# A change to a kernel

A Trainium2 kernel in Tile for eight cores. Each change is traced through the code before it is run; then its result is given, and at the end why.

## The inputs

From the reference program:

~~~python
D_MODEL = 1024
BATCH = 1
SEQ = 512
DEPTH = 2
GRID_W = 64
CTX_LEN = 256
HEAD_DIM = 64
N_Q_HEADS = 8
N_KV_HEADS = 2
Q_PER_KV = N_Q_HEADS // N_KV_HEADS
ATTN_WIDTH = N_Q_HEADS * HEAD_DIM
KV_WIDTH = N_KV_HEADS * HEAD_DIM
WINDOW = 128
BLOCK = 128
ROPE_BASE = 10000.0
POOL_WINDOWS = (2, 4, 8, 16)
POOL_GROUP = 64
POOL_WIDTH = POOL_GROUP * len(POOL_WINDOWS)
CONV_WIDTH = 256
CONV_K = 31
N_BRANCH = 3
SPLIT_POOL = POOL_WIDTH
SPLIT_Q = SPLIT_POOL + ATTN_WIDTH
SPLIT_K = SPLIT_Q + KV_WIDTH
SPLIT_V = SPLIT_K + KV_WIDTH
SPLIT_CONV = SPLIT_V + 2 * CONV_WIDTH
IN_WIDTH = SPLIT_CONV + N_BRANCH * D_MODEL
D_FF = 4 * D_MODEL
ALPHA = (2 * DEPTH) ** 0.25
BETA = (8 * DEPTH) ** -0.25
LN_EPS = 1e-5
NEG = -1e30
kernel_name = "hybrid_pool_swa_conformer_deepnorm_dit"
_drawn_inputs = setup_float32
def setup_float32(seed: int = 0) -> dict:
    key = jax.random.key(0)
    ks = jax.random.split(key, 32)
    f = jnp.float32
    D = D_MODEL
    def nrm(k, shape, s):
        return jax.random.normal(k, shape, f) * s
    return {
        "x": nrm(ks[0], (BATCH, SEQ, D), 1.0),
        "c": nrm(ks[1], (BATCH, D), 1.0),
        "ctx": nrm(ks[2], (BATCH, CTX_LEN, D), 1.0),
        "c_ctx": nrm(ks[3], (D,), 1.0),
        "w_mod": nrm(ks[4], (DEPTH, D, 6 * D), 0.5 * D ** -0.5),
        "b_mod": nrm(ks[5], (DEPTH, 6 * D), 0.02),
        "w_in": nrm(ks[6], (DEPTH, D, IN_WIDTH), D ** -0.5),
        "b_in": nrm(ks[7], (DEPTH, IN_WIDTH), 0.02),
        "pool_w": nrm(ks[8], (DEPTH, len(POOL_WINDOWS), POOL_GROUP, POOL_GROUP), POOL_GROUP ** -0.5),
        "pool_scale": 1.0 + nrm(ks[9], (DEPTH, POOL_WIDTH), 0.02),
        "w_pool_out": nrm(ks[10], (DEPTH, POOL_WIDTH, D), POOL_WIDTH ** -0.5),
        "attn_sink": nrm(ks[11], (DEPTH, N_Q_HEADS), 0.5),
        "w_attn_out": nrm(ks[12], (DEPTH, ATTN_WIDTH, D), ATTN_WIDTH ** -0.5),
        "conv_w": nrm(ks[13], (DEPTH, CONV_K, CONV_WIDTH), CONV_K ** -0.5),
        "conv_b": nrm(ks[14], (DEPTH, CONV_WIDTH), 0.02),
        "conv_ln_g": 1.0 + nrm(ks[15], (DEPTH, CONV_WIDTH), 0.02),
        "conv_ln_b": nrm(ks[16], (DEPTH, CONV_WIDTH), 0.02),
        "w_conv_out": nrm(ks[17], (DEPTH, CONV_WIDTH, D), CONV_WIDTH ** -0.5),
        "w_out": nrm(ks[18], (DEPTH, D, D), BETA * D ** -0.5),
        "ln1_g": 1.0 + nrm(ks[19], (DEPTH, D), 0.02),
        "ln1_b": nrm(ks[20], (DEPTH, D), 0.02),
        "w_mlp1": nrm(ks[21], (DEPTH, D, D_FF), D ** -0.5),
        "b_mlp1": nrm(ks[22], (DEPTH, D_FF), 0.02),
        "w_mlp2": nrm(ks[23], (DEPTH, D_FF, D), BETA * D_FF ** -0.5),
        "b_mlp2": nrm(ks[24], (DEPTH, D), 0.02),
        "ln2_g": 1.0 + nrm(ks[25], (DEPTH, D), 0.02),
        "ln2_b": nrm(ks[26], (DEPTH, D), 0.02),
    }
def setup_float32(seed=0):
    import zlib
    import numpy as np
    out = dict(_drawn_inputs(seed))
    spreads = {}
    factors = {'ctx': 8.0,
     'c_ctx': 4.197,
     'b_mod': 3.352,
     'b_in': 8.0,
     'pool_scale': 8.0,
     'attn_sink': 8.0,
     'w_attn_out': 2.76,
     'conv_b': 8.0,
     'conv_ln_g': 8.0,
     'conv_ln_b': 8.0,
     'b_mlp1': 8.0,
     'b_mlp2': 8.0}
    for name, (base, spread) in spreads.items():
        noise = np.random.default_rng([zlib.crc32(name.encode()), seed]).standard_normal(out[name].shape)
        drawn = base * np.exp(spread * noise) if base else spread * noise
        out[name] = __import__('jax').numpy.asarray(drawn.astype(out[name].dtype))
    for name, factor in factors.items():
        out[name] = (out[name] * factor).astype(out[name].dtype)
    return out
def setup_inputs():
    return {k: jnp.asarray(v).astype(jnp.bfloat16) for k, v in setup_float32(0).items()}
~~~

## The kernel

This version passes the check below. Parts that the changes do not touch are left out, as marked.

~~~python
import ml_dtypes
import numpy as np
from concourse import bass, mybir
BF = mybir.dt.bfloat16
F32 = mybir.dt.float32
AF = mybir.ActivationFunctionType
ALU = mybir.AluOpType
AX = mybir.AxisListType
RG = [list(range(8))]
ALPHA = 4.0 ** 0.25
EPS = 1e-5
NEG = -1e30
NG = 3
T = 256
f = 32
CTX = 2
NWARM = 7
def input_shard_spec():
    m = ("core_a", "core_b", "hbm")
    return {
        "w_mod": (None, m, None),
        "ctx": (None, m, None),
        "c": (None, m),
        "c_ctx": (m,),
        "w_mlp1": (None, None, m),
        "b_mlp1": (None, m),
        "w_mlp2": (None, m, None),
    }
def _tables():
    bf = ml_dtypes.bfloat16
    a = np.arange(128)
    ident = np.eye(128, dtype=np.float32)
    up = np.where(a[:, None] < a[None, :], NEG, 0.0).astype(np.float32)
    lo = np.where(a[:, None] > a[None, :], NEG, 0.0).astype(np.float32)
    swap = np.zeros((128, 128), np.float32)
    swap[a, a ^ 16] = 1.0
    mi = (a[:, None] % 64 == np.arange(64)[None, :]).astype(np.float32)
    gm = (a[:, None] // 32 == np.arange(4)[None, :]).astype(np.float32)
    blk = 0.25 * (a[:, None] % 32 == a[None, :] % 32)
    cb = np.concatenate([ident, up, lo, swap, mi, gm, blk], axis=1).astype(bf)
    t = np.arange(512)
    inv = 10000.0 ** (-np.arange(16, dtype=np.float64) / 16)
    d = np.arange(64)
    pos = np.where(d[:, None] < 32, (t // 64)[None, :], (t % 64)[None, :])
    ang = pos * inv[d % 16][:, None]
    sgn = np.where((d % 32) < 16, 1.0, -1.0)[:, None]
# ... lines 47 to 49 left out
    icnt = np.zeros((8, 768), np.float32)
# ... lines 51 to 60 left out
    return cb, rope, icnt, taps.reshape(8, 32).astype(bf)
def v1(n):
    return .06 + n / 960
def v2(n):
    return .065 + n / 1920
def sc(n):
    return .095 + n / 1200
class Tok:
    __slots__ = ("t",)
    def __init__(self, t=0.0):
        self.t = t
class Ev:
    def __init__(self):
        self.tok = None
    def set(self, tok):
        self.tok = tok
TICK = 3.4133
T0 = 19.9
KINDS = ("qkv", "conv", "dwconv", "attn", "gates", "convnorm", "pool", "phase2", "mlp", "phase4")
PRIO = {}
for _k, _a, _b in (
        ("qkv", (-13.8, -11.1, -20.5), (114.8, 122.6, 124.4)),
        ("conv", (-1.8, 9.2, 38.7), (156.2, 93.2, 215.3)),
        ("dwconv", (0.3, 75.0, 54.7), (36.7, 152.3, 193.9)),
        ("attn", (-1.5, 67.3, 94.2), (28.1, 28.9, -11.2)),
        ("gates", (18.1, 34.9, 97.2), (95.8, 178.8, -4.2)),
        ("convnorm", (-4.9, 4.6, 59.9), (73.7, 53.7, 117.7)),
        ("pool", (36.4, 36.9, 90.8), (90.3, 11.7, 199.9)),
        ("phase2", (52.4, -5.4, -2.5), (54.2, 128.9, 159.3)),
        ("mlp", (69.4, 13.6, 103.4), (137.6, 7.1, -5.4)),
        ("phase4", (-8.1, 22.5, 3.0), (115.8, 199.2, 20.7)),
# ... lines 92 to 94 left out
BIAS = 0.001
PRIO_X = {"modB": 36.4, "late": 58.5, "w0": 79.9, "w1": 106.9}
ORDER = [0, 1, 2]
LAT = {"PE": 0.2, "V": 0.14, "S": 0.16, "CD": 0.38, "D": 1.9, "P": 0.2}
class Sched:
    def __init__(self, banks):
        self.free_at = {"PE": 0.0, "V": 0.0, "S": 0.0, "D": 0.0, "P": 0.0}
        self.banks = [0.0] * banks
        self.threads = []
        self.n = 0
        self.cols = {}
        self.hot = {}
    def rate(self, i):
        if self.cols.get(i - 1, 0.0) < 3060:
            self.hot[i] = 0
            return 0.5
        self.hot[i] = self.hot.get(i - 1, 0) + 1
        return 1.0 if self.hot[i] == 1 else 0.8125
    def pe(self, t, work):
        while work > 1e-6:
            i = int(t / TICK + 1e-9)
            r = self.rate(i)
            w = min(work, ((i + 1) * TICK - t) * r)
            self.cols[i] = self.cols.get(i, 0.0) + w * 2200
            work -= w
            t = t + w / r + 1e-7
        return t
    def add(self, gen, prio):
        self.n += 1
        th = [prio, self.n, gen, None]
        self.threads.append(th)
        self.step(th, None)
    def step(self, th, val):
        try:
            th[3] = th[2].send(val)
        except StopIteration:
            th[3] = None
            self.threads.remove(th)
    def est(self, th):
# ... lines 134 to 149 left out
        return t
    def free(self, tok):
        self.banks.append(tok.t)
    def run(self):
# ... lines 154 to 187 left out
def kernel(tc, ins, outs):
# ... lines 189 to 191 left out
    cb_d = nc.inline_tensor(cb_np, name="tab_cb")
# ... lines 193 to 198 left out
    E = mybir.EngineType
# ... lines 200 to 203 left out
def _emit(tc, nc, ins, out, wp, ap, tp, pp, pid, gpid, cb_d, rope_d, icnt_d, taps_d):
    V, S, PE, dma, gdma = nc.vector, nc.scalar, nc.tensor, nc.sync.dma_start, nc.gpsimd.dma_start
    sch = Sched(8)
    last_pe = [None]
    def mm(*a, **k):
        last_pe[0] = PE.matmul(*a, **k)
    def psum(dt=F32):
        n = 512 if dt == F32 else 1024
        t_ = pp.tile([128, n], dt, name="ps_f" if dt == F32 else "ps_b", tag="ps")
        return t_
    x = ins["x"][0]
    xt = ap.tile([96, 1024], BF, name="xt", tag="ff0")
    dma(out=xt[0:64, :], in_=x.rearrange("(g s) d -> g s d", g=2)[:, bass.ds(pid * 32, 32), :])
    sdma = S.dma_start
    c2 = wp.tile([2, 128], BF, name="c2")
# ... lines 219 to 221 left out
    cb = wp.tile([128, 708], BF, name="cb")
    sdma(out=cb[:, 0:128], in_=cb_d[:, 0:128])
    cb_rest = lambda: dma(out=cb[:, 128:708], in_=cb_d[:, 128:708])
    ident, mup, mlo, swap, mi = cb[:, 0:128], cb[:, 128:256], cb[:, 256:384], cb[:, 384:512], cb[:, 512:576]
    wmod = {}
    def mod_pieces(l):
        t_ = wp.tile([128, 6144], BF, name=f"wmod{l}", tag="wmod")
        wmod[l] = t_
        src = ins["w_mod"][l]
        return [(lambda h=h: dma(out=t_[:, h * 1024:(h + 1) * 1024], in_=src[:, h * 1024:(h + 1) * 1024]), .79) for h in range(6)]
    def win_pieces(l):
        wi = wp.tile([128, 8, 672], BF, name=f"win{l}", tag="wmod" if l else "win0")
        win[l] = wi
        src = ins["w_in"][l].rearrange("(k p) c -> p k c", p=128)
        ps = [(0, 64, pid * 64 + 256, .73), (64, 64, (pid // 4) * 64 + 768, .73), (128, 64, (pid // 4) * 64 + 896, .73),
              (192, 32, pid * 32 + 1024, .45), (224, 32, pid * 32, .45), (256, 32, pid * 32 + 1280, .45)]
        r = [(lambda o=o, n=n, c=c: dma(out=wi[:, :, o:o + n], in_=src[:, :, bass.ds(c, n)]), d) for o, n, c, d in ps]
        for h in range(4):
            r.append((lambda h=h: dma(out=wi[:, h * 2:h * 2 + 2, 288:672], in_=src[:, h * 2:h * 2 + 2, bass.ds(pid * 384 + 1536, 384)]), 0.58))
        return r
    def wb_pieces(l):
        t_ = wp.tile([128, 8, 1024], BF, name=f"wb{l}", tag="wb")
        wb[l] = t_
        a = ins["w_attn_out"][l].rearrange("(r i p) n -> i r p n", i=4, p=16)
        c = ins["w_conv_out"][l].rearrange("(r i p) n -> i r p n", i=2, p=16)
        po = ins["w_pool_out"][l].rearrange("(k p) n -> p k n", p=128)
        r = [(lambda i=i: dma(out=t_[:, i, :], in_=a[i]), .79) for i in range(4)]
        r += [(lambda i=i: dma(out=t_[:, 4 + i, :], in_=c[i]), .79) for i in range(2)]
        r += [(lambda i=i: dma(out=t_[:, 6 + i, :], in_=po[:, i, :]), .79) for i in range(2)]
        return r
    def big_pieces(store, l, nm, src, K, n, step):
        t_ = wp.tile([128, K, n], BF, name=f"{nm}{l}", tag=nm)
        store[l] = t_
        s_ = src.rearrange("(k p) n -> p k n", p=128)
        return [(lambda h=h: dma(out=t_[:, h:h + step, :], in_=s_[:, h:h + step, :]), step * n * 256 / 334e3) for h in range(0, K, step)]
    win, wb, wo, w1, w2 = {}, {}, {}, {}, {}
    rA = wp.tile([32, 128], BF, name="rA")
    rB = wp.tile([105, 128], BF, name="rB")
    rM = wp.tile([96, 128], BF, name="rM")
# ... lines 261 to 270 left out
    skb = wp.tile([128, 2], BF, name="skb")
    taps = wp.tile([128, 2, 16], BF, name="taps")
    gfin = wp.tile([128, 256], BF, name="gfin")
    bfin = wp.tile([128, 256], BF, name="bfin")
    blk = wp.tile([128, 128], F32, name="blk")
    bd = wp.tile([128, 2, 2, 256], BF, name="bd")
    pw1 = wp.tile([128, 2, 2, 64], BF, name="pw1")
    def small_params(after):
        def gdma(**k):
            i_ = nc.gpsimd.dma_start(**k)
            tc.add_manual_dep(i_.ins, after.ins.name, mybir.DependencyInfo(mybir.DependencyClass.Sync, mybir.DependencyReason.DATA),
                              reason="after the first exchanges")
        nc.gpsimd.memset(taps[:], 0.0)
        gdma(out=skb[:], in_=ins["attn_sink"][:, bass.ds(gpid, 1)].rearrange("l o -> o l").to_broadcast([128, 2]))
        def conv_taps(l):
            for s in range(2):
                gdma(out=taps[s * 64:s * 64 + 32, l, 0:16 - s],
                     in_=ins["conv_w"][l][s:31:2, :].rearrange("t c -> c t")[bass.ds(gpid * 32, 32), :])
# ... lines 289 to 309 left out
    rope = wp.tile([128, 1024], BF, name="rope")
    icnt = wp.tile([128, 768], F32, name="icnt")
# ... lines 312 to 318 left out
        dma(out=rB[i * 16:i * 16 + 16, :], in_=ins[nm].rearrange("l (k p) -> (l k) p", p=128))
    dma(out=rB[80:88, :], in_=ins["b_mlp1"].rearrange("l (k p) -> (l k) p", p=128))
    dma(out=rB[88:92, :], in_=ins["pool_scale"].rearrange("l (k p) -> (l k) p", p=128))
    loaded = {}
    def loader():
# ... lines 324 to 333 left out
        for nm, mk, gate in plan:
            if gate:
                yield evs[gate]
            for fn, d in mk():
                tok = yield ("D", d, [])
                i_ = fn()
                if last_pe[0] is not None:
                    tc.add_manual_dep(i_.ins, last_pe[0].ins.name,
# ... lines 342 to 347 left out
    ones = wp.tile([128, 1], BF, name="ones")
    V.memset(ones[:], 1.0)
    onesD = wp.tile([128, 128], BF, name="onesD")
    V.memset(onesD[:], 1.0 / 1024)
    onesC = wp.tile([128, 128], BF, name="onesC")
    V.memset(onesC[:], 1.0 / 256)
    eps = wp.tile([128, 1], F32, name="eps")
    V.memset(eps[:], EPS)
    def bc(p8, k=8):
        return p8.unsqueeze(2).to_broadcast([128, k, f])
    def bm(pf, k=8):
        return pf.unsqueeze(1).to_broadcast([128, k, f])
    def k8(ps_):
        return ps_[:, 0:8 * f].rearrange("p (c t) -> p c t", t=f)
    cf = wp.tile([2, 128], F32, name="cf")
# ... lines 363 to 366 left out
    sc2 = wp.tile([2, 128], BF, name="sc2")
# ... lines 368 to 370 left out
    scT = wp.tile([128, 2], BF, name="scT")
    S.activation(scT[:], pst[:, 0:2], AF.Copy)
    pm0 = psum()
    def compute_mod(l, pm, c0, c1):
        for c in range(c0, c1):
            mm(pm[:, (c - c0) * 2:(c - c0) * 2 + 2], wmod[l][:, c * 128:(c + 1) * 128], scT[:], start=True, stop=True)
    def share_mod(l, pm, c0, c1):
        n = (c1 - c0) * 2
        mine = wp.tile([128, n], F32, name=f"mmine{l}{c0}")
        V.tensor_copy(mine[:], pm[:, 0:n])
        allm = ap.tile([128, 8, n], F32, name=f"mall{l}{c0}", tag=f"oam{l}{c0}")
        with tc.collective(replica_groups=RG, shared_outs=[allm[:]], sems=1, stream="mod") as cc:
            (rv,) = cc.sems
            inc = cc.remote_dma_broadcast_einops(allm[:], mine[:], remote_sem=rv, repeat="R p e -> S p R e")
            cc.wait_inc(rv, inc, acquire=[allm[:]])
        return allm
    def spread_mod(l, allm, c0, c1):
        v0, v1 = c0 // 8, c1 // 8
        m = mods[l]
        for t in range(2):
            V.tensor_reduce(m[:, t, v0:v1, :].rearrange("p v k -> p (v k)"),
                            allm[:].rearrange("p r (e t) -> p t e r", t=2)[:, t], axis=AX.X, op=ALU.add)
        V.tensor_tensor(m[:, :, v0:v1, :].rearrange("p t v k -> p t (v k)"), m[:, :, v0:v1, :].rearrange("p t v k -> p t (v k)"),
                        prM[:, l, c0:c1].unsqueeze(1).to_broadcast([128, 2, c1 - c0]), op=ALU.add)
    mods = {l: wp.tile([128, 2, 6, 8], F32, name=f"mod{l}") for l in range(2)}
    st = wp.tile([96, 2, 6], F32, name="st")
# ... lines 397 to 399 left out
    mv = wp.tile([96, 2], F32, name="mv")
    V.bn_aggr(mv[:], st[:])
    rs = wp.tile([96, 1], F32, name="rs")
# ... lines 403 to 407 left out
    xn = ap.tile([96, 1024], BF, name="xn", tag="ff1")
# ... lines 409 to 420 left out
    for g in order:
        n_ = tp.tile([128, 8, f], BF, name="n0", tag=f"h{g}")
# ... lines 423 to 427 left out
        Hn[g] = ap.tile([128, 8, 8, f], BF, name=f"Hn{g}", tag=f"P{g}")
# ... lines 429 to 437 left out
    prM = wp.tile([128, 2, 48], F32, name="prM")
# ... lines 439 to 446 left out
    for g in order:
        X[g] = ap.tile([128, 8, f], BF, name=f"X{g}", tag=f"X{g}")
# ... lines 449 to 451 left out
    prA = wp.tile([128, 32], F32, name="prA")
    for t0 in sch.free_at:
        sch.free_at[t0] = T0
# ... lines 455 to 458 left out
    prB = wp.tile([128, 105], F32, name="prB")
    sk = wp.tile([128, 2], F32, name="sk")
    dg = wp.tile([128, 2, 16, 64], BF, name="dg")
# ... lines 462 to 485 left out
    def gbias(l):
        t_ = wp.tile([128, 2, 8], F32, name=f"gb{l}")
        V.tensor_tensor(t_[:], mods[l][:, :, 5, :], prB[:, 64 + 8 * l:72 + 8 * l].unsqueeze(1).to_broadcast([128, 2, 8]), op=ALU.mult)
        gb[l] = t_
    def modB():
        yield loaded["m0"]
        for l, c0, c1, w_, e in ((0, 16, 48, "m0", "mod0"), (1, 0, 48, "wm1", "mod1")):
# ... lines 493 to 508 left out
    def layer_norm(u, k, on, tu, g):
        p = yield ("ps", "PE", [tu])
        pm = psum()
        t = yield ("PE", .027 * k, [tu], 1)
        for i in range(k):
            mm(pm[:, 0:f], on[:], u[:, i, :], start=(i == 0), stop=(i == k - 1))
        t = yield ("V", v1(k * f), [t])
        d = tp.tile([128, 8, f], BF, name="ln_d", tag=f"ln_d{g}")
        V.tensor_tensor(d[:, 0:k, :], u[:, 0:k, :], bm(pm[:, 0:f], k), op=ALU.subtract)
        sch.free(t)
        q = tp.tile([128, 8, f], BF, name="ln_q", tag=f"ln_q{g}")
        t = yield ("S", sc(k * f), [t])
        S.activation(q[:, 0:k, :], d[:, 0:k, :], AF.Square)
        p = yield ("ps", "PE", [t])
        pv = psum()
        t = yield ("PE", .027 * k, [t], 1)
        for i in range(k):
            mm(pv[:, 0:f], on[:], q[:, i, :], start=(i == 0), stop=(i == k - 1))
        t = yield ("S", .17, [t])
        r = tp.tile([128, f], F32, name="ln_r", tag=f"ln_r{g}")
        S.activation(r[:], pv[:, 0:f], AF.Ln, bias=eps[:])
        sch.free(t)
        t = yield ("S", .12, [t])
        rb = tp.tile([128, f], BF, name="ln_rb", tag=f"ln_rb{g}")
        S.activation(rb[:], r[:], AF.Exp, scale=-0.5)
        t = yield ("V", v2(k * f), [t])
        n = tp.tile([128, 8, f], BF, name="ln_n", tag=f"ln_q{g}")
        V.tensor_tensor(n[:, 0:k, :], d[:, 0:k, :], bm(rb[:], k), op=ALU.mult)
        return n, t
    wide = {}
    def spread(l, which, tag, src, after):
        t = yield ("S", .31, after)
        w_ = wp.tile([128, 8, f], BF, name=f"w_{tag}{l}", tag=f"w_{tag}")
        S.activation(w_[:], bc(src), AF.Copy)
        wide[which] = (w_, t)
# ... lines 544 to 570 left out
    def affine(dst, n, a, b_, tn, g):
        t = yield ("V", v2(256), [tn])
        t_ = tp.tile([128, 8, f], BF, name="aff", tag=f"aff{g}")
        V.tensor_tensor(t_[:], n, wide[a][0][:], op=ALU.mult)
        t = yield ("V", v2(256), [t])
        V.tensor_tensor(dst, t_[:], wide[b_][0][:], op=ALU.add)
        return t
    def exchange(buf, src, stream, dur, tsrc, **pat):
        own = pat.pop("own", None)
        own = buf[:] if own is None else own
        t = yield ("CD", dur, [Tok(tsrc.t + .38)])
        with tc.collective(replica_groups=RG, shared_outs=[own], sems=1, stream=stream) as cc:
            (rv,) = cc.sems
            d_ = pat.pop("dst", None)
            inc = cc.remote_dma_broadcast_einops(buf[:] if d_ is None else d_, src, remote_sem=rv, **pat)
            cc.wait_inc(rv, inc, acquire=[own])
        return t
    def gather_h(l, g, h, th):
        dst = ap.tile([128, 8, 8, f], BF, name=f"H{g}", tag=f"H{g}")
        t = yield from exchange(dst, h[:].rearrange("p k f -> p (k f)"), f"g{g}", 1.46, th,
                                dst=dst[:].rearrange("p r k f -> p r (k f)"), repeat="R p e -> S p R e")
        return dst, t
    def start_h(g):
# ... lines 594 to 596 left out
        H[0, g] = ap.tile([128, 8, 8, f], BF, name=f"H{g}", tag=f"H{g}")
# ... lines 598 to 623 left out
    def layer(l):
# ... lines 625 to 628 left out
        pqk, papb, pcb = prA[:, 18 + l:19 + l], prA[:, 20 + l:21 + l], prB[:, 103 + l:104 + l]
        Q, K, VV, F_, G_, FT, GT, FA, FTA = {}, {}, {}, {}, {}, {}, {}, {}, {}
# ... lines 631 to 636 left out
        XL = ap.tile([128, 544], BF, name="XL", tag=f"XL{l}")
        XC = ap.tile([128, 288], BF, name="XC", tag="XC") if not last else None
# ... lines 639 to 642 left out
        for g in full:
            F_[g] = ap.tile([128, T], BF, name=f"F{g}", tag=f"F{g}")
            FA[g] = ap.tile([64, T], BF, name=f"FA{g}", tag=f"FA{g}")
        wdep = [loaded["win1"]] if last else []
        def qkv(g):
# ... lines 648 to 660 left out
            for h in range(2):
                tv_ = yield ("PE", .22, [(HE, HE2)[h][l, g]])
                for k in range(h * 4, h * 4 + 4):
                    o = k % 2 * 64
                    mm(pv[o:o + 64, 0:T], wi[:, k, 128:192], rhs(k), start=(k < 2), stop=(k > 5))
            K[g] = ap.tile([64, T], BF, name=f"K{g}", tag=f"K{g}")
            Q[g] = ap.tile([64, T], BF, name=f"Q{g}", tag=f"Q{g}")
            if g == CTX:
                if not last:
                    t1 = yield ("V", .39, [t])
                    V.tensor_scalar(Q[g][:], p1[0:64, 0:T], pqk[0:64, :], 0.125, op0=ALU.add, op1=ALU.mult)
                t = yield ("S", .36, [t])
                S.activation(K[g][:], p1[64:128, 0:T], AF.Identity, bias=pqk[64:128, :])
                sch.free(t)
            else:
                if not last:
                    yield loaded["rope"]
                t1 = yield ("V", .395, [t])
                r1 = tp.tile([128, T], BF, name="rt1", tag=f"rt1{g}")
                V.scalar_tensor_tensor(r1[:], p1[:, 0:T], pqk, rope[:, g * T:g * T + T], op0=ALU.add, op1=ALU.mult)
                t2 = yield ("V", .395, [t])
                r2 = tp.tile([128, T], BF, name="rt2", tag=f"rt2{g}")
                V.scalar_tensor_tensor(r2[:], p1[:, 0:T], pqk, rope[:, 512 + g * T:512 + g * T + T], op0=ALU.add, op1=ALU.mult)
                sch.free(t2)
                p = yield ("ps", "PE", [t2])
                pq = psum()
                t = yield ("PE", .45, [t2])
                for o in range(2):
                    mm(pq[0:64, o * T:o * T + T], ident[:, o * 64:o * 64 + 64], r1[:], start=True, stop=False)
                    mm(pq[0:64, o * T:o * T + T], swap[:, o * 64:o * 64 + 64], r2[:], start=False, stop=True)
                t1 = yield ("S", .3, [t])
                S.activation(K[g][:], pq[0:64, T:2 * T], AF.Copy)
                t = yield ("V", .33, [t])
                V.tensor_scalar(Q[g][:], pq[0:64, 0:T], 0.125, None, op0=ALU.mult)
                t = Tok(max(t.t, t1.t))
                sch.free(t)
            tqk = t
            t = yield ("S", .36, [tv_])
            vT = tp.tile([128, T], BF, name="vT", tag=f"vT{g}")
            S.activation(vT[:], pv[:, 0:T], AF.Identity, bias=pvb)
            sch.free(t)
            p = yield ("ps", "PE", [t])
# ... lines 703 to 706 left out
            VV[g] = ap.tile([128, 2, 64], BF, name=f"V{g}", tag=f"V{g}")
# ... lines 708 to 711 left out
        def conv(g):
# ... lines 713 to 724 left out
            sg = tp.tile([128, T], F32, name="sg", tag=f"sg{g}")
            V.tensor_scalar(sg[64:96, :], p2[64:96, 0:T], papb[64:96, :], -44.0, op0=ALU.add, op1=ALU.max)
            tp_ = yield ("V", .39, [t])
            V.tensor_scalar(xp[32:64, 15 + o:15 + o + T], p2[32:64, 0:T], papb[32:64, :], None, op0=ALU.add)
            tb = yield ("S", .31, [tb])
            S.activation(sg[64:96, :], sg[64:96, :], AF.Exp, scale=-1.0)
            yield ("S", .36, [t])
            S.activation(xp[96:128, 14 + o:14 + o + T], p2[32:64, 0:T], AF.Identity, bias=papb[32:64, :])
            tb = yield ("S", .31, [tb])
            S.activation(sg[64:96, :], sg[64:96, :], AF.Ln, bias=1.0)
            tb = yield ("S", .31, [tb])
            S.activation(sg[0:32, :], sg[64:96, :], AF.Exp, scale=-1.0)
            t = yield ("V", .4, [tb])
            V.scalar_tensor_tensor(xp[0:32, 15 + o:15 + o + T], p2[0:32, 0:T], papb[0:32, :], sg[0:32, :], op0=ALU.add, op1=ALU.mult)
            sch.free(t)
            t = yield ("V", .15, [t])
            V.tensor_copy(xp[64:96, 14 + o:14 + o + T], xp[0:32, 15 + o:15 + o + T])
            ev["xp", g].set(t)
        def dwconv(g):
            parts = [(CTX, 0, 0, 512), (CTX, 128, 128, 640)] if g == CTX else [(0, 0, 0, 0), (1, T, 0, T)]
            W = 128 if g == CTX else T
            ts = []
            for g2 in ([CTX] if g == CTX else [0, 1]):
                ts.append((yield ev["xp", g2]))
            ts.append((yield evs["dg"]))
            tl_ = yield evs["late"]
            yield loaded["rope"]
            p = yield ("ps", "PE", ts)
            xp = XC if g == CTX else XL
            pc = psum()
            for h in range(4):
                t = yield ("PE", .43 * W / T, ts)
                for j in range(h * 4, h * 4 + 4):
                    for i, (g2, o, fo, io) in enumerate(parts):
                        mm(pc[i * 64:i * 64 + 64, 0:W], dg[:, l, j, :], xp[:, o + 2 * j:o + 2 * j + W], start=(j == 0), stop=(j == 15))
            tfr, fin = [], {}
            tpe = t
            for i, (g2, o, fo, io) in enumerate(parts):
                tw = yield ("V", v1(W), [tpe])
                pw = tp.tile([128, T], F32, name="pw", tag=f"sg{g2}")
                V.tensor_tensor(pw[96:128, 0:W], pc[i * 64 + 32:i * 64 + 64, 0:W], icnt[96:128, io:io + W], op=ALU.mult)
                tc_ = yield ("S", sc(W) + .05, [tpe, tl_])
                S.activation(F_[g2][64:96, fo:fo + W], pc[i * 64:i * 64 + 32, 0:W], AF.Identity, bias=pcb[64:96, :])
                tfr.append(Tok(max(tc_.t, tw.t)))
                t = yield ("V", v1(W), [tw])
                V.tensor_tensor(F_[g2][96:128, fo:fo + W], pw[96:128, 0:W], xp[96:128, 14 + o:14 + o + W], op=ALU.subtract)
                fin[g2] = Tok(max(t.t, tc_.t, fin[g2].t if g2 in fin else 0))
            for g2 in fin:
                ev["fc", g2].set(fin[g2])
            sch.free(Tok(max(x_.t for x_ in tfr)))
        def attn(g):
            ts = []
            for g2 in ([CTX] if g == CTX else [CTX, 0, 1]):
                ts.append((yield ev["qkv", g2]))
            ts.append((yield evs["sk"]))
            mx = tp.tile([128, 2, 3], F32, name="mx", tag=f"mx{g}")
            V.tensor_copy(mx[:], sk[:, l:l + 1].unsqueeze(2).to_broadcast([128, 2, 3]))
            ac = tp.tile([128, 2, 3], F32, name="ac", tag=f"ac{g}")
# ... lines 783 to 809 left out
            nm = tp.tile([128, 2], F32, name="nm", tag=f"nm{g}")
            Pr = tp.tile([128, 2, 640], BF, name="Pr", tag=f"Pr{g}")
            PT = tp.tile([128, 2, 640], BF, name="PT", tag=f"PT{g}")
            dn = tp.tile([128, 2], F32, name="dn", tag=f"dn{g}")
            dgn = tp.tile([128, 2, 128], BF, name="dgn", tag=f"dgn{g}")
# ... lines 815 to 864 left out
            for i in range(max(nbs)):
                for b_ in range(2):
                    if i >= nbs[b_]:
                        continue
                    kb = locs[b_][i - 2] if i >= 2 else i
                    vg = kb // 2 if i >= 2 else CTX
                    mm(po[b_ * 64:b_ * 64 + 64, 0:128], VV[vg][:, kb % 2, :], PT[:, b_, i * 128:i * 128 + 128],
                       start=(i == 0), stop=(i == nbs[b_] - 1))
            t1 = yield ("V", v1(128), [t])
            V.tensor_copy(FA[g][:, 0:128], po[0:64, 0:128])
            t = yield ("S", sc(128), [t])
            S.activation(FA[g][:, 128:256], po[64:128, 0:128], AF.Copy)
            t = Tok(max(t.t, t1.t))
            sch.free(t)
            ev["fa", g].set(t)
        def gates(g):
            tH = yield HE[l, g]
            for w_ in wdep:
                yield w_
            wi = win[l]
            if not last:
                yield loaded["wg0"]
            G_[g] = ap.tile([128, 3, T], BF, name=f"G{g}", tag=f"G{g}")
            for c in range(3):
                p = yield ("ps", "PE", [tH])
                pg = psum()
                for h in range(2):
                    t = yield ("PE", .43, [(HE, HE2)[h][l, g]])
                    for k in range(h * 4, h * 4 + 4):
                        mm(pg[:, 0:T], wi[:, k, 288 + c * 128:288 + c * 128 + 128], H[l, g][:, :, k, :], start=(k == 0), stop=(k == 7))
                t = yield ("V", .39, [t])
                e = tp.tile([128, T], F32, name="ge", tag=f"ge{c % 2}{g}")
                V.tensor_scalar(e[:], pg[:, 0:T], (prB[:, 100 + c:101 + c] if l else prA[:, 12 + c:13 + c]), -44.0, op0=ALU.add, op1=ALU.max)
                sch.free(t)
                t = yield ("S", .31, [t])
                S.activation(e[:], e[:], AF.Exp, scale=-1.0)
                t = yield ("S", .31, [t])
                S.activation(e[:], e[:], AF.Ln, bias=1.0)
                t = yield ("S", .31, [t])
                S.activation(G_[g][:, c, :], e[:], AF.Exp, scale=-1.0)
            GT[g] = ap.tile([128, 8, 3, f], BF, name=f"GT{g}", tag=f"GT{g}")
            t = yield from exchange(GT[g], G_[g][:], f"x{g}", .55, t, rearrange="R p c (S f) -> S p R c f")
            ev["gt", g].set(t)
        def feats(g):
            tb = yield ev["fc", g]
            FT[g] = ap.tile([128, 4, f], BF, name=f"FT{g}", tag=f"FT{g}")
            t = yield from exchange(FT[g], F_[g][64:128, :].rearrange("p (s f) -> p s f", f=f), f"c{g}", .1, tb,
                                    rearrange="R (i p) S f -> S (R p) i f", sizes={"p": 16})
            ev["ft", g].set(t)
        def featsa(g):
            ta = yield ev["fa", g]
            FTA[g] = ap.tile([128, 4, f], BF, name=f"FTA{g}", tag=f"FTA{g}")
            t = yield from exchange(FTA[g], FA[g][:].rearrange("p (s f) -> p s f", f=f), f"g{g}", .1, ta,
                                    rearrange="R (i p) S f -> S (R p) i f", sizes={"p": 16})
            ev["fta", g].set(t)
        cvs, pls = {}, {}
        def convnorm(g):
            tf = yield ev["ft", g]
            n, t = yield from layer_norm(FT[g][:, 0:2, :], 2, onesC, tf, g)
            z = tp.tile([128, 2, f], F32, name="z", tag=f"z{g}")
# ... lines 925 to 928 left out
            zc = tp.tile([128, 2, f], F32, name="zc", tag=f"zc{g}")
# ... lines 930 to 937 left out
            cv = tp.tile([128, 2, f], BF, name="cv", tag=f"cv{g}")
# ... lines 939 to 941 left out
        def pool(g):
# ... lines 943 to 950 left out
            pl = tp.tile([128, 2, f], BF, name="pl", tag=f"pl{g}")
# ... lines 952 to 957 left out
        def phase2(g):
# ... lines 959 to 966 left out
            xa = tp.tile([128, 8, f], BF, name="xa", tag=f"xa{g}")
# ... lines 968 to 970 left out
            for br, wk in ((0, (6, 7)), (2, (4, 5)), (1, (0, 1, 2, 3))):
# ... lines 972 to 988 left out
                y = tp.tile([128, 8, f], BF, name=f"y{br}", tag=f"y{br}{g}")
# ... lines 990 to 992 left out
                if len(ys) == 2:
                    t01 = yield ("V", .2, [t])
                    m01 = tp.tile([128, 8, f], BF, name="m01", tag=f"m01{g}")
                    V.tensor_tensor(m01[:], ys[0][:], ys[1][:], op=ALU.add)
            t = yield ("V", .2, [t])
            mm_ = tp.tile([128, 8, f], BF, name="mm", tag=f"mm{g}")
# ... lines 999 to 1008 left out
            u = tp.tile([128, 8, f], BF, name="u", tag=f"u{g}")
            ut = tp.tile([128, 8, f], BF, name="ut", tag=f"ge0{g}")
# ... lines 1011 to 1015 left out
            X[g] = ap.tile([128, 8, f], BF, name=f"X{g}", tag=f"X{g}")
            t = yield from affine(X[g][:], n1[:], (l, "l1g"), (l, "l1b"), t, g)
            n2, t = yield from layer_norm(X[g], 8, onesD, t, g)
            h = tp.tile([128, 8, f], BF, name="h", tag=f"h{g}")
# ... lines 1020 to 1025 left out
        R8, PTL = {}, {}
        def mlp(g):
# ... lines 1028 to 1030 left out
            ff = ap.tile([128, 4, T], BF, name=f"ff{g}", tag=f"ff{g}")
            tfs = []
            pend = None
            def evac(c, p_, t):
                t = yield ("S", .36, [t])
                rl = tp.tile([128, T], BF, name="rl", tag=f"rl{c % 2}{g}")
                S.activation(rl[:], p_[:, 0:T], AF.Relu, bias=prB[:, 80 + 4 * l + c:81 + 4 * l + c])
                sch.free(t)
                t = yield ("V", .2, [t])
                V.tensor_tensor(ff[:, c, :], rl[:], rl[:], op=ALU.mult)
                tfs.append(t)
# ... lines 1042 to 1054 left out
            Pt = PTL[g] = ap.tile([128, 2, 8, 4, f], BF, name=f"P{g}", tag=f"P{g}")
            tl = []
            def evac2(j, p_, t):
                dst = Pt[:, j // 2].rearrange("p s m t -> p m s t")[:, j % 2 * 2:j % 2 * 2 + 2]
                srcp = p_[:].rearrange("p (m s t) -> p m s t", m=2, t=f)
# ... lines 1060 to 1089 left out
        def sums(g):
            for h in range(2):
                tl = yield ev["pt", g, h]
                if h == 0:
                    R8[g] = ap.tile([128, 2, 8, 4, f], BF, name=f"R8{g}", tag=f"H{g}")
                t = yield from exchange(R8[g], PTL[g][:, h].rearrange("p s m t -> p s (m t)"), f"{'gx'[h]}{g}", .73, tl, own=R8[g][:, h],
                                        dst=R8[g][:, h].rearrange("p r m t -> p r (m t)"), rearrange="R p S e -> S p R e")
                ev["r8", g, h].set(t)
        def phase4(g):
# ... lines 1099 to 1102 left out
            xa = tp.tile([128, 8, f], BF, name="xa4", tag=f"xa4{g}")
            V.scalar_tensor_tensor(xa[:], X[g][:], ALPHA, bc(gb[l][:, lc, :]), op0=ALU.mult, op1=ALU.add)
            yield evs[f"wideB{l}"]
            u = tp.tile([128, 8, f], BF, name="u", tag=f"u{g}")
            tu = []
            for h in range(2):
                tr = yield ev["r8", g, h]
                if h == 0:
                    p = yield ("ps", "PE", [tr])
                    p_ = psum()
                t = yield ("PE", .45, [tr])
                for r in range(8):
                    mm(p_[:, h * 128:h * 128 + 128], ident, R8[g][:, h, r, :, :], start=(r == 0), stop=(r == 7))
                t = yield ("V", v1(128), [t])
                V.tensor_tensor(u[:, h::2, :], p_[:, h * 128:h * 128 + 128].rearrange("p (q t) -> p q t", t=f), xa[:, h::2, :], op=ALU.add)
                tu.append(t)
            sch.free(t)
            n1, t = yield from layer_norm(u, 8, onesD, t, g)
            X[g] = ap.tile([128, 8, f], BF, name=f"X{g}", tag=f"X{g}")
            t = yield from affine(X[g][:], n1[:], (l, "l2g"), (l, "l2b"), t, g)
            tm = yield evs["wideC"]
            n2, t = yield from layer_norm(X[g], 8, onesD, t, g)
            h = tp.tile([128, 8, f], BF, name="h", tag=f"h{g}")
# ... lines 1126 to 1131 left out
        def finish(g):
            yield ev["h2", g]
            xa = tp.tile([128, 2, 4, f], BF, name="xa4", tag=f"xa4{g}")
            for h in range(2):
                txa = yield ("V", .2, [])
                V.scalar_tensor_tensor(xa[:, h], X[g][:, h::2, :], ALPHA, gb[l][:, 0, h::2].unsqueeze(2).to_broadcast([128, 4, f]),
                                       op0=ALU.mult, op1=ALU.add)
            st = tp.tile([128, 2, 6], F32, name="st4", tag=f"st4{g}")
            for h in range(2):
                tr = yield ev["r8", g, h]
                if h == 0:
                    p = yield ("ps", "PE", [tr])
                    p_ = psum()
                pu = p_[:, h * 128:h * 128 + 128]
                t = yield ("PE", .51, [tr, txa])
                mm(pu, xa[:, h].rearrange("p q t -> p (q t)"), ident, start=True, stop=False)
                for r in range(8):
                    mm(pu, R8[g][:, h, r].rearrange("p q t -> p (q t)"), ident, start=False, stop=(r == 7))
                t = yield ("V", v1(128), [t])
                V.bn_stats(st[:, h, :], pu)
            mv = tp.tile([128, 4], F32, name="mv4", tag=f"mv4{g}")
# ... lines 1153 to 1160 left out
            t = yield ("V", .07, [t])
            V.tensor_copy(mv[:, 2:4], pm[:, 0:2])
            sch.free(t)
            ts = yield ("V", .07, [t])
            V.scalar_tensor_tensor(mv[:, 0:1], mv[:, 2:3], mv[:, 2:3], mv[:, 3:4], op0=ALU.mult, op1=ALU.subtract)
            t = yield ("V", .4, [t])
            d = tp.tile([128, 256], F32, name="d4", tag=f"ge0{g}")
            V.scalar_tensor_tensor(d[:], p_[:, 0:256], mv[:, 2:3], gfin[:], op0=ALU.subtract, op1=ALU.mult)
            sch.free(t)
            ts = yield ("S", .17, [ts])
            rs4 = tp.tile([128, 1], F32, name="rs4", tag=f"rs4{g}")
            S.activation(rs4[:], mv[:, 0:1], AF.Ln, bias=eps[:], scale=-1.0)
            ts = yield ("S", .12, [ts])
            S.activation(rs4[:], rs4[:], AF.Exp, scale=-0.5)
            t = yield ("V", .4, [t, ts])
            o_ = tp.tile([128, 256], BF, name="o_", tag=f"m01{g}")
            V.scalar_tensor_tensor(o_[:], d[:], rs4[:], bfin[:], op0=ALU.mult, op1=ALU.add)
            oa = ap.tile([128, 8, 256], BF, name=f"oa{g}", tag=f"P{g}")
# ... lines 1179 to 1183 left out
        def go(fn, i, g):
            k = "phase4" if fn is finish else fn.__name__
            sch.add(fn(g), PRIO[l, k, g])
# ... lines 1187 to 1198 left out
    def second():
        yield evs["mod1"]
        layer(1)
# ... lines 1202 to 1204 left out
~~~

## The check

Each version is built for the chip and then run in the instruction-level simulator with its race detector on. The run must end, and the outputs must be finite and agree with the reference within bounds. A version can fail by a data race, a semaphore race, a deadlock, NaN or inf, wrong values, a read of memory that it has not written, or a refusal by the build. The simulator fills memory that was never written with NaN and refuses most reads of bytes that still belong to an earlier tile. Tile gives a tile its slot at its first write; tiles of one tag take their slots in the order in which the code first writes them, while other ready work may be reordered; a deadlock over slots is found when the kernel is built. The race detector takes semaphore waits and drains, with what follows from them, as order. Queue order serves between TensorE's matmuls and transposes, except in the row-tile case below; on another engine it does not order a compute instruction's write after an earlier compute instruction's read, whatever the distance. It also counts as data races, when nothing orders them, two engines on one PSUM bank and 32-partition quadrant, reads included; two matmuls from different row tiles of one tiling mode into one bank and quadrant; and two Pool instructions in which different Q7 cores both read or both write the same 16 partitions, the cores being counted from each operand's start partition. A wait on an engine's compute instruction covers its earlier compute instructions. Most reads of SBUF or PSUM bytes last written under another tensor's name are refused, padding included.

## Change 1, to the kernel above

~~~diff
--- before.py
+++ after.py
@@ -37,7 +37,7 @@
     mi = (a[:, None] % 64 == np.arange(64)[None, :]).astype(np.float32)
     gm = (a[:, None] // 32 == np.arange(4)[None, :]).astype(np.float32)
     blk = 0.25 * (a[:, None] % 32 == a[None, :] % 32)
-    cb = np.concatenate([ident, up, lo, swap, mi, gm, blk], axis=1).astype(bf)
+    cb = np.concatenate([ident, up, lo, swap, mi, gm, blk, ident[:, 0:64] / 8, swap[:, 0:64] / 8], axis=1).astype(bf)
     t = np.arange(512)
     inv = 10000.0 ** (-np.arange(16, dtype=np.float64) / 16)
     d = np.arange(64)
@@ -79,21 +79,21 @@
 KINDS = ("qkv", "conv", "dwconv", "attn", "gates", "convnorm", "pool", "phase2", "mlp", "phase4")
 PRIO = {}
 for _k, _a, _b in (
-        ("qkv", (-13.8, -11.1, -20.5), (114.8, 122.6, 124.4)),
-        ("conv", (-1.8, 9.2, 38.7), (156.2, 93.2, 215.3)),
-        ("dwconv", (0.3, 75.0, 54.7), (36.7, 152.3, 193.9)),
-        ("attn", (-1.5, 67.3, 94.2), (28.1, 28.9, -11.2)),
-        ("gates", (18.1, 34.9, 97.2), (95.8, 178.8, -4.2)),
-        ("convnorm", (-4.9, 4.6, 59.9), (73.7, 53.7, 117.7)),
-        ("pool", (36.4, 36.9, 90.8), (90.3, 11.7, 199.9)),
-        ("phase2", (52.4, -5.4, -2.5), (54.2, 128.9, 159.3)),
-        ("mlp", (69.4, 13.6, 103.4), (137.6, 7.1, -5.4)),
-        ("phase4", (-8.1, 22.5, 3.0), (115.8, 199.2, 20.7)),
+        ("qkv", (-8.1, -24.0, -5.8), (146.8, 141.2, 127.5)),
+        ("conv", (-22.1, 10.7, 35.7), (134.4, 91.9, 172.2)),
+        ("dwconv", (5.0, 60.8, 103.9), (105.0, 99.9, -12.2)),
+        ("attn", (-6.9, 15.3, 86.3), (79.1, 119.7, 104.4)),
+        ("gates", (5.4, 85.0, 86.8), (158.1, 184.6, 124.4)),
+        ("convnorm", (-8.6, 13.8, 20.1), (95.4, 89.9, 68.3)),
+        ("pool", (56.5, 79.6, 45.4), (33.4, 223.8, 186.0)),
+        ("phase2", (10.0, -1.4, 12.6), (129.4, 135.9, 159.5)),
+        ("mlp", (59.1, 17.4, 78.1), (139.1, 28.8, 82.9)),
+        ("phase4", (66.6, 50.4, 44.8), (36.2, 128.0, 42.9)),
 ):
     for _g in range(3):
         PRIO[0, _k, _g], PRIO[1, _k, _g] = _a[_g], _b[_g]
-BIAS = 0.001
-PRIO_X = {"modB": 36.4, "late": 58.5, "w0": 79.9, "w1": 106.9}
+BIAS = 0.002
+PRIO_X = {"modB": 21.9, "late": 29.1, "w0": 38.6, "w1": 30.6}
 ORDER = [0, 1, 2]
 LAT = {"PE": 0.2, "V": 0.14, "S": 0.16, "CD": 0.38, "D": 1.9, "P": 0.2}
 class Sched:
@@ -219,10 +219,11 @@
     sdma(out=c2[0:1, :], in_=ins["c"][:, :])
     sdma(out=c2[1:2, :], in_=ins["c_ctx"][:].unsqueeze(0))
     sdma(out=xt[64:96, :], in_=ins["ctx"][0])
-    cb = wp.tile([128, 708], BF, name="cb")
+    cb = wp.tile([128, 836], BF, name="cb")
     sdma(out=cb[:, 0:128], in_=cb_d[:, 0:128])
-    cb_rest = lambda: dma(out=cb[:, 128:708], in_=cb_d[:, 128:708])
+    cb_rest = lambda: dma(out=cb[:, 128:836], in_=cb_d[:, 128:836])
     ident, mup, mlo, swap, mi = cb[:, 0:128], cb[:, 128:256], cb[:, 256:384], cb[:, 384:512], cb[:, 512:576]
+    id8, sw8 = cb[:, 708:772], cb[:, 772:836]
     wmod = {}
     def mod_pieces(l):
         t_ = wp.tile([128, 6144], BF, name=f"wmod{l}", tag="wmod")
@@ -663,14 +664,14 @@
                 for k in range(h * 4, h * 4 + 4):
                     o = k % 2 * 64
                     mm(pv[o:o + 64, 0:T], wi[:, k, 128:192], rhs(k), start=(k < 2), stop=(k > 5))
-            K[g] = ap.tile([64, T], BF, name=f"K{g}", tag=f"K{g}")
-            Q[g] = ap.tile([64, T], BF, name=f"Q{g}", tag=f"Q{g}")
+            QK = ap.tile([64, 2 * T], BF, name=f"QK{g}", tag=f"QK{g}")
+            Q[g], K[g] = QK[:, 0:T], QK[:, T:2 * T]
             if g == CTX:
                 if not last:
                     t1 = yield ("V", .39, [t])
                     V.tensor_scalar(Q[g][:], p1[0:64, 0:T], pqk[0:64, :], 0.125, op0=ALU.add, op1=ALU.mult)
-                t = yield ("S", .36, [t])
-                S.activation(K[g][:], p1[64:128, 0:T], AF.Identity, bias=pqk[64:128, :])
+                t = yield ("V", .39, [t])
+                V.tensor_scalar(K[g][:], p1[64:128, 0:T], pqk[64:128, :], None, op0=ALU.add)
                 sch.free(t)
             else:
                 if not last:
@@ -686,13 +687,10 @@
                 pq = psum()
                 t = yield ("PE", .45, [t2])
                 for o in range(2):
-                    mm(pq[0:64, o * T:o * T + T], ident[:, o * 64:o * 64 + 64], r1[:], start=True, stop=False)
-                    mm(pq[0:64, o * T:o * T + T], swap[:, o * 64:o * 64 + 64], r2[:], start=False, stop=True)
-                t1 = yield ("S", .3, [t])
-                S.activation(K[g][:], pq[0:64, T:2 * T], AF.Copy)
-                t = yield ("V", .33, [t])
-                V.tensor_scalar(Q[g][:], pq[0:64, 0:T], 0.125, None, op0=ALU.mult)
-                t = Tok(max(t.t, t1.t))
+                    mm(pq[0:64, o * T:o * T + T], (id8, ident[:, 64:128])[o], r1[:], start=True, stop=False)
+                    mm(pq[0:64, o * T:o * T + T], (sw8, swap[:, 64:128])[o], r2[:], start=False, stop=True)
+                t = yield ("S", .55, [t])
+                S.activation(QK[:], pq[0:64, :], AF.Copy)
                 sch.free(t)
             tqk = t
             t = yield ("S", .36, [tv_])
@@ -728,8 +726,6 @@
             V.tensor_scalar(xp[32:64, 15 + o:15 + o + T], p2[32:64, 0:T], papb[32:64, :], None, op0=ALU.add)
             tb = yield ("S", .31, [tb])
             S.activation(sg[64:96, :], sg[64:96, :], AF.Exp, scale=-1.0)
-            yield ("S", .36, [t])
-            S.activation(xp[96:128, 14 + o:14 + o + T], p2[32:64, 0:T], AF.Identity, bias=papb[32:64, :])
             tb = yield ("S", .31, [tb])
             S.activation(sg[64:96, :], sg[64:96, :], AF.Ln, bias=1.0)
             tb = yield ("S", .31, [tb])
@@ -738,7 +734,7 @@
             V.scalar_tensor_tensor(xp[0:32, 15 + o:15 + o + T], p2[0:32, 0:T], papb[0:32, :], sg[0:32, :], op0=ALU.add, op1=ALU.mult)
             sch.free(t)
             t = yield ("V", .15, [t])
-            V.tensor_copy(xp[64:96, 14 + o:14 + o + T], xp[0:32, 15 + o:15 + o + T])
+            V.tensor_copy(xp[64:128, 14 + o:14 + o + T], xp[0:64, 15 + o:15 + o + T])
             ev["xp", g].set(t)
         def dwconv(g):
             parts = [(CTX, 0, 0, 512), (CTX, 128, 128, 640)] if g == CTX else [(0, 0, 0, 0), (1, T, 0, T)]
@@ -749,29 +745,43 @@
             ts.append((yield evs["dg"]))
             tl_ = yield evs["late"]
             yield loaded["rope"]
-            p = yield ("ps", "PE", ts)
             xp = XC if g == CTX else XL
-            pc = psum()
+            pcs = []
+            for i in range(2):
+                p = yield ("ps", "PE", ts)
+                pcs.append(psum())
             for h in range(4):
                 t = yield ("PE", .43 * W / T, ts)
                 for j in range(h * 4, h * 4 + 4):
                     for i, (g2, o, fo, io) in enumerate(parts):
-                        mm(pc[i * 64:i * 64 + 64, 0:W], dg[:, l, j, :], xp[:, o + 2 * j:o + 2 * j + W], start=(j == 0), stop=(j == 15))
-            tfr, fin = [], {}
-            tpe = t
-            for i, (g2, o, fo, io) in enumerate(parts):
-                tw = yield ("V", v1(W), [tpe])
-                pw = tp.tile([128, T], F32, name="pw", tag=f"sg{g2}")
-                V.tensor_tensor(pw[96:128, 0:W], pc[i * 64 + 32:i * 64 + 64, 0:W], icnt[96:128, io:io + W], op=ALU.mult)
-                tc_ = yield ("S", sc(W) + .05, [tpe, tl_])
-                S.activation(F_[g2][64:96, fo:fo + W], pc[i * 64:i * 64 + 32, 0:W], AF.Identity, bias=pcb[64:96, :])
-                tfr.append(Tok(max(tc_.t, tw.t)))
+                        mm(pcs[i][i * 64:i * 64 + 64, 0:W], dg[:, l, j, :], xp[:, o + 2 * j:o + 2 * j + W], start=(j == 0), stop=(j == 15))
+            fin, tws, tcs = {}, [], []
+            pws = [tp.tile([128, T], F32, name="pw", tag=f"sg{g2}") for g2 in ((2,) if g == CTX else (0, 1))]
+            if g == CTX:
+                pws = pws * 2
+            def evac(i, eng, tin):
+                g2, o, fo, io = parts[i]
+                pc = pcs[i]
+                if eng == "V":
+                    x_ = yield ("V", v1(W), [tin])
+                    V.tensor_tensor(pws[i][96:128, io % 256:io % 256 + W], pc[i * 64 + 32:i * 64 + 64, 0:W], icnt[96:128, io:io + W], op=ALU.mult)
+                else:
+                    x_ = yield ("S", sc(W) + .05, [tin, tl_])
+                    S.activation(F_[g2][64:96, fo:fo + W], pc[i * 64:i * 64 + 32, 0:W], AF.Identity, bias=pcb[64:96, :])
+                return x_
+            tv0 = yield from evac(0, "V", t)
+            ts1 = yield from evac(1, "S", t)
+            tv1 = yield from evac(1, "V", ts1)
+            sch.free(tv1)
+            ts0 = yield from evac(0, "S", tv0)
+            sch.free(ts0)
+            for i, tw, tc_ in ((0, tv0, ts0), (1, tv1, ts1)):
+                g2, o, fo, io = parts[i]
                 t = yield ("V", v1(W), [tw])
-                V.tensor_tensor(F_[g2][96:128, fo:fo + W], pw[96:128, 0:W], xp[96:128, 14 + o:14 + o + W], op=ALU.subtract)
+                V.tensor_tensor(F_[g2][96:128, fo:fo + W], pws[i][96:128, io % 256:io % 256 + W], xp[96:128, 14 + o:14 + o + W], op=ALU.subtract)
                 fin[g2] = Tok(max(t.t, tc_.t, fin[g2].t if g2 in fin else 0))
             for g2 in fin:
                 ev["fc", g2].set(fin[g2])
-            sch.free(Tok(max(x_.t for x_ in tfr)))
         def attn(g):
             ts = []
             for g2 in ([CTX] if g == CTX else [CTX, 0, 1]):
@@ -870,11 +880,9 @@
                     vg = kb // 2 if i >= 2 else CTX
                     mm(po[b_ * 64:b_ * 64 + 64, 0:128], VV[vg][:, kb % 2, :], PT[:, b_, i * 128:i * 128 + 128],
                        start=(i == 0), stop=(i == nbs[b_] - 1))
-            t1 = yield ("V", v1(128), [t])
-            V.tensor_copy(FA[g][:, 0:128], po[0:64, 0:128])
-            t = yield ("S", sc(128), [t])
-            S.activation(FA[g][:, 128:256], po[64:128, 0:128], AF.Copy)
-            t = Tok(max(t.t, t1.t))
+            for b_ in range(2):
+                t = yield ("V", v1(128), [t])
+                V.tensor_copy(FA[g][:, b_ * 128:b_ * 128 + 128], po[b_ * 64:b_ * 64 + 64, 0:128])
             sch.free(t)
             ev["fa", g].set(t)
         def gates(g):
@@ -1107,16 +1115,15 @@
             tu = []
             for h in range(2):
                 tr = yield ev["r8", g, h]
-                if h == 0:
-                    p = yield ("ps", "PE", [tr])
-                    p_ = psum()
+                p = yield ("ps", "PE", [tr])
+                p_ = psum()
                 t = yield ("PE", .45, [tr])
                 for r in range(8):
-                    mm(p_[:, h * 128:h * 128 + 128], ident, R8[g][:, h, r, :, :], start=(r == 0), stop=(r == 7))
+                    mm(p_[:, 0:128], ident, R8[g][:, h, r, :, :], start=(r == 0), stop=(r == 7))
                 t = yield ("V", v1(128), [t])
-                V.tensor_tensor(u[:, h::2, :], p_[:, h * 128:h * 128 + 128].rearrange("p (q t) -> p q t", t=f), xa[:, h::2, :], op=ALU.add)
+                V.tensor_tensor(u[:, h::2, :], p_[:, 0:128].rearrange("p (q t) -> p q t", t=f), xa[:, h::2, :], op=ALU.add)
                 tu.append(t)
-            sch.free(t)
+                sch.free(t)
             n1, t = yield from layer_norm(u, 8, onesD, t, g)
             X[g] = ap.tile([128, 8, f], BF, name=f"X{g}", tag=f"X{g}")
             t = yield from affine(X[g][:], n1[:], (l, "l2g"), (l, "l2b"), t, g)
@@ -1136,13 +1143,13 @@
                 txa = yield ("V", .2, [])
                 V.scalar_tensor_tensor(xa[:, h], X[g][:, h::2, :], ALPHA, gb[l][:, 0, h::2].unsqueeze(2).to_broadcast([128, 4, f]),
                                        op0=ALU.mult, op1=ALU.add)
+            pus = []
             st = tp.tile([128, 2, 6], F32, name="st4", tag=f"st4{g}")
             for h in range(2):
                 tr = yield ev["r8", g, h]
-                if h == 0:
-                    p = yield ("ps", "PE", [tr])
-                    p_ = psum()
-                pu = p_[:, h * 128:h * 128 + 128]
+                p = yield ("ps", "PE", [tr])
+                pus.append(psum())
+                pu = pus[h][:, 0:128]
                 t = yield ("PE", .51, [tr, txa])
                 mm(pu, xa[:, h].rearrange("p q t -> p (q t)"), ident, start=True, stop=False)
                 for r in range(8):
@@ -1163,10 +1170,12 @@
             sch.free(t)
             ts = yield ("V", .07, [t])
             V.scalar_tensor_tensor(mv[:, 0:1], mv[:, 2:3], mv[:, 2:3], mv[:, 3:4], op0=ALU.mult, op1=ALU.subtract)
-            t = yield ("V", .4, [t])
             d = tp.tile([128, 256], F32, name="d4", tag=f"ge0{g}")
-            V.scalar_tensor_tensor(d[:], p_[:, 0:256], mv[:, 2:3], gfin[:], op0=ALU.subtract, op1=ALU.mult)
-            sch.free(t)
+            for h in range(2):
+                t = yield ("V", .25, [t])
+                V.scalar_tensor_tensor(d[:, h * 128:h * 128 + 128], pus[h][:, 0:128], mv[:, 2:3], gfin[:, h * 128:h * 128 + 128],
+                                       op0=ALU.subtract, op1=ALU.mult)
+                sch.free(t)
             ts = yield ("S", .17, [ts])
             rs4 = tp.tile([128, 1], F32, name="rs4", tag=f"rs4{g}")
             S.activation(rs4[:], mv[:, 0:1], AF.Ln, bias=eps[:], scale=-1.0)
~~~

### Trace

1. The hunks in diff order.
 - `_tables`: `cb` gains `ident[:, 0:64] / 8` and `swap[:, 0:64] / 8`.
 - `PRIO`, `BIAS`, `PRIO_X`: new numbers for the emission order.
 - `cb` becomes `[128, 836]`, the second load covers 128:836, and `id8`, `sw8` are named.
 - `qkv`: one tile `QK` (tag `QK{g}`) replaces `K{g}` and `Q{g}`. The CTX K evacuation moves from S to V, and one S copy drains all of `pq`.
 - `conv`: the S write of `xp[96:128]` goes, and the last V copy spans 64 partitions.
 - `dwconv`: two PSUM tiles instead of one, `pws`, and a local `evac`.
 - `attn`: both `FA` halves are copied by V.
 - `phase4`: one bank per half, freed per half.
 - `finish`: one bank per half in `pus`, and two writes into `d`.

2. Table widths. The old sum is 4*128 + 64 + 4 + 128 = 708. The new sum is 708 + 64 + 64 = 836, so `id8 = cb[:, 708:772]` and `sw8 = cb[:, 772:836]` lie exactly on the two new blocks. Who writes them? `cb_rest` loads `cb[:, 128:836]`, the same DMA that brings `swap`. The values 1/8 are exact in bf16. Growth is 256 bytes per partition.

3. `qkv`, image groups. For o=0, `mm(pq[0:64, 0:256], id8, r1)` gives r1[m]/8 for m<64, and `sw8` adds r2[m^16]/8. That is the old 0.125 scale, applied before the copy instead of in it. For o=1 the stationaries are `ident[:, 64:128]` and `swap[:, 64:128]`, as before, into columns 256:512. Does the second `start=True` harm columns 0:256? The Trainium skill's page on PSUM says `first_mm` clears bits over the bank, not data, and the first group has already had its `stop`. `S.activation(QK[:], pq[0:64, :], AF.Copy)` reads 512 fp32, one bank, and fills Q at 0:256 and K at 256:512, matching `Q[g], K[g] = QK[:, 0:T], QK[:, T:2 * T]`.

4. `qkv`, CTX. With `not last`, V writes Q, then `V.tensor_scalar(K[g][:], p1[64:128, 0:T], pqk[64:128, :], None, op0=ALU.add)` writes K. The input starts at partition 64, its scalar also at 64, and the output at 0 with 64 partitions. One PSUM tensor input is legal on VectorE. In layer 1 only the K half of `QK2` is written. Can the Q half be read then? `F_` and `FA` are made only `for g in full`, and the printed guard already left Q[CTX] unwritten in the last layer; K readers use columns 256:512 alone. The body of `attn` that slices Q and K is partly left out; the names are now slices rather than tiles, and `layer_norm` already subslices a slice (`FT[g][:, 0:2, :]` then `u[:, i, :]`).

5. Does sharing one slot prolong a hold? Old Q was dropped after `attn(g)`, while K stayed for the other image group's `attn` too. The layer-1 write of either previously had to wait for the K readers anyway, so the joint slot waits for the same set of accessors. Bytes: 512 + 512 became 1024.

6. `conv`. The removed line wrote `xp[96:128, 14+o:14+o+T]` as `p2[32:64]` plus `papb[32:64]`. V already writes the same sum to `xp[32:64, 15+o:15+o+T]`, and `V.tensor_copy(xp[64:128, 14 + o:...], xp[0:64, 15 + o:...])` now moves it: row 32+r goes to row 96+r. For g=0 the target columns are 14..269, for g=1 270..525, as before. Source and target partitions are disjoint, starting at 0 and 64. Rows 0:32 come from the `scalar_tensor_tensor` just before, rows 32:64 from the earlier V write. The skill's page on VectorE warns that program order does not make a same-engine read-after-write safe; here both writes and the read name the tracked tile `xp`, so Tile emits the wait. `ev["xp", g]` follows the copy.

7. `dwconv` matmuls. `pcs[0][0:64, 0:W]` and `pcs[1][64:128, 0:W]`, j from 0 to 15, start at j=0, stop at j=15. Each accumulation has its own bank, so neither start touches the other. Both are column tiles 0 and 64 with K=128, not different row tiles. Readers: `evac(0)` takes bank 0 rows 0:32 by S and 32:64 by V; `evac(1)` takes bank 1 rows 64:96 by S and 96:128 by V. Emission is V on 0, S on 1, V on 1, S on 0. Can S and V meet in one bank? Within a tile they are serialized by Tile, and they also use different quadrants.

8. `pws`. Image: tiles under `sg0` and `sg1`, `io % 256` is 0 for both 0 and 256, W=256. CTX: one tile under `sg2`, io 512 gives 0:128, io 640 gives 128:256. `icnt[96:128, 640:768]` ends at the tile's 768 columns. Each `pw` half is written by its `evac(i, "V")` before the subtract reads it under the same name. Does `sg{g}` from `conv` still hold its slot? Its last read comes before `ev["xp", g2]` is set, which `dwconv` yields on. The subtract has both inputs starting at partition 96, one quadrant.

9. PSUM counts. `dwconv` frees bank 1 at `sch.free(tv1)`, after S and V of index 1, and bank 0 at `sch.free(ts0)`, after both of index 0: two takes, two frees, each after the last read is emitted. `phase4` takes and frees once per half. `finish` takes two plus `pm`; the frees are one for `pm` and one per half in the d loop. With two image groups it holds at most 2*2 + 2 = 6 of `Sched(8)`. Could a thread holding one bank wait for a second while all others hold too? `dwconv` requests both back to back once its inputs exist. The body of `run` is left out, so the exact peak under the new `PRIO` cannot be formed.

10. `finish` names. `p_` is no longer bound; the printed uses became `pus[h][:, 0:128]`. Lines 1153 to 1160 are left out; what prints after them needs `pm` and `mv`. The d halves pair with `gfin[:, h*128:h*128+128]`, the same layout as `p_[:, 0:256]`, and `bn_stats` reads `pu` before the frees.

11. `attn`. For b_=1, `po[64:128, 0:128]` goes to `FA[g][:, 128:256]`, as S did. `sch.free(t)` follows both.

12. `PRIO` order. Streams carry the same exchanges, each group's behind a data event of its own, and every core emits the same program. A layer-1 rewrite of a tag such as `QK2` ahead of a layer-0 `attn` is the open question; it needs the CTX chain through `phase4` to finish first, and nothing printed shows it overtaking.

13. Weighing. No fault follows from the printed lines. The riskiest new access is the joined copy into `xp[64:128]`, closed by the V write `xp[32:64, 15 + o:15 + o + T]` ahead of it in the same tile. What remains is a slot deadlock from the new emission order with more banks held, possible but unsupported. The forecast is that the version will pass.

Verdict before the run: it passes the check (chance of passing: 86 in 100).

### Result

The version passed the check.

## Why change 1 passed

A near version deadlocked:

~~~text
concourse.bass_interp.DeadlockException: Deadlock detected!
Tile pw_1205 (needed by I-1391, InstTensorTensor from kernel.py::765) is waiting for a slot of tag 'sg2' of pool 'tp' (bufs=1); all of that tag's slots are held by pw_1204.
If the tiles on a line above must be live at the same time, raise bufs= for their tag or give some of them another tag.
Core 0, ins I-1401, InstTensorTensor from kernel.py::537 deadlocked waiting for instruction I-1391, InstTensorTensor from kernel.py::765 to start in instruction I-1401
Core 0, ins I-1415, InstTensorTensor from kernel.py::575 deadlocked waiting for instruction I-1401, InstTensorTensor from kernel.py::537 to complete in instruction I-1415
[cut]
~~~

From that version to this one:

~~~diff
--- before.py
+++ after.py
@@ -757,5 +757,7 @@
                         mm(pcs[i][i * 64:i * 64 + 64, 0:W], dg[:, l, j, :], xp[:, o + 2 * j:o + 2 * j + W], start=(j == 0), stop=(j == 15))
             fin, tws, tcs = {}, [], []
-            pws = [tp.tile([128, T], F32, name="pw", tag=f"sg{g2}") for g2 in ((2, 2) if g == CTX else (0, 1))]
+            pws = [tp.tile([128, T], F32, name="pw", tag=f"sg{g2}") for g2 in ((2,) if g == CTX else (0, 1))]
+            if g == CTX:
+                pws = pws * 2
             def evac(i, eng, tin):
                 g2, o, fo, io = parts[i]
~~~

The place where this could most easily break is the scratch tile `pw` in `dwconv` for the context group. The new order runs `evac(0, "V", t)` and `evac(1, "V", ts1)` before either subtract, so both products must be live together.

The near version took two tiles with `(2, 2) if g == CTX`, both under tag `sg2`, which has one slot. The message says `pw_1205`, needed by the `InstTensorTensor` I-1391, waits while `pw_1204` holds that slot. Counted from the hunk header `@@ -757,5 +757,7 @@`, line 765 of the near version is the `V.tensor_tensor` that multiplies by `icnt`, so I-1391, which needs the second tile, is the second `icnt` multiply. `pw_1204` is freed only after its reader, the subtract for i=0, which the code writes later on the same engine. So, with the order on that engine kept as written (`tc.manual_schedule` lists `E.DVE`), the wait cannot end. I-1401 and I-1415 are queued behind it.

The passing version makes one tile with `(2,)` and `pws = pws * 2`. `io % 256` turns 512 and 640 into columns 0:128 and 128:256 of a tile 256 wide, so both products fit one slot without overlap. The image groups use separate tags, `sg0` and `sg1`. The old loop was safe with one slot because each `pw` was written and subtracted before the next.

The message shows that the tag has one slot (`bufs=1`) and that `pw_1204` still holds it. That a slot passes on only after its tile's last access is Tile's rule, which the message does not spell out.

On a chip. No chip run of this version is shown, and a pass in the simulator leaves that open.

The trace in hindsight. The forecast was right. Step 8 decided it: one `sg2` tile, halves 0:128 and 128:256. It did not ask what two live tiles under that tag would do, and step 13 named the `xp[64:128]` copy as the riskiest access instead.

Step 5: `Q{g}` had its own tag; the slot of the joint tag `QK{g}` is held for K's readers too.

Steps 4, 9, 10 and 12 rested partly on left-out lines of `attn`, `run` and `finish`; step 12 also guessed at the emission order. The pass settles those doubts: no slot deadlock under the new `PRIO`, and no unbound name in `finish`.

To carry over. When a change moves all writes of a scratch tile ahead of all its reads, count how many tiles of that tag must be live at once against its slots, and check that halves sharing one tile have disjoint columns.
